# A change to a kernel

A Trainium2 kernel in raw Bass. Each change is traced through the code before it is run; then its result is given, and at the end why.

## The inputs

From the reference program:

~~~python
D_MODEL = 2048
BATCH = 1
SEQ = 256
DEPTH = 1
D_MIX = D_MODEL
SB_HEAD_DIM = 64
SB_WIDTH = D_MIX // 4
SB_HEADS = SB_WIDTH // SB_HEAD_DIM
SSM_WIDTH = D_MIX // 4
SSM_GROUP_CH = 16
SSM_GROUPS = SSM_WIDTH // SSM_GROUP_CH
SSM_STATE = 64
DIFF_WIDTH = D_MIX - SB_WIDTH - SSM_WIDTH
DIFF_HEAD_DIM = 64
DIFF_V_DIM = 2 * DIFF_HEAD_DIM
DIFF_HEADS = DIFF_WIDTH // DIFF_V_DIM
IN_COLS = 3 * SB_WIDTH + SSM_WIDTH + 3 * DIFF_WIDTH
N_GROUPS = 4
EXPERTS_PER_GROUP = 8
N_EXPERTS = N_GROUPS * EXPERTS_PER_GROUP
TOP_K_IN_GROUP = 2
D_EXPERT = D_MODEL // 4
Q_BLOCK = 128
EPS = 1e-6
kernel_name = 'hybrid_sb_s5_diffattn_hmoe'
~~~

The reference program's inputs, by name, type and shape:

~~~text
x: float32 [1, 256, 2048]
norm_mix_g: float32 [1, 2048]
w_in: float32 [1, 2048, 5120]
sb_norm_g: float32 [1, 512]
ssm_lam_re: float32 [1, 32, 64]
ssm_lam_im: float32 [1, 32, 64]
ssm_b_re: float32 [1, 32, 64, 16]
ssm_b_im: float32 [1, 32, 64, 16]
ssm_c_re: float32 [1, 32, 16, 64]
ssm_c_im: float32 [1, 32, 16, 64]
ssm_d: float32 [1, 32, 16]
ssm_log_dt: float32 [1, 32]
ssm_w_glu: float32 [1, 512, 512]
ssm_b_glu: float32 [1, 512]
ssm_norm_g: float32 [1, 512]
diff_lq1: float32 [1, 64]
diff_lk1: float32 [1, 64]
diff_lq2: float32 [1, 64]
diff_lk2: float32 [1, 64]
diff_subln_g: float32 [1, 128]
w_out: float32 [1, 2048, 2048]
norm_ffn_g: float32 [1, 2048]
router_group_w: float32 [1, 2048, 4]
router_group_b: float32 [1, 4]
router_expert_w: float32 [1, 4, 2048, 8]
router_expert_b: float32 [1, 4, 8]
expert_w1: float32 [1, 32, 2048, 512]
expert_w3: float32 [1, 32, 2048, 512]
expert_w2: float32 [1, 32, 512, 2048]
final_norm_g: float32 [2048]
~~~

## The kernel

This version passes the check below. Parts that the changes do not touch are left out, as marked.

~~~python
import concourse.bass as bass
from concourse import mybir
from contextlib import ExitStack
import math
D = 2048
T = 256
P = 128
TB = T // P
DC = D // P
SBW = D // 4
SBH = SBW // 64
SSW = D // 4
SG, SN, SC = SSW // 16, 64, 16
ST = SG * SN // P
DFH = (D - SBW - SSW) // 128
IN_COLS = 3 * SBW + SSW + 3 * (D - SBW - SSW)
NG, EPG = 4, 8
NE = NG * EPG
# ... lines 19 to 23 left out
NEG = -1e30
# ... lines 25 to 27 left out
SLOT = 64
QE = P // SLOT
QG = 4
HG = QG // QE
ITERS = NE // QE
GROUPS = NE // QG
BANKS, BANKS_0 = (0, 1, 5), (1, 5, 6)
PASSES = T // SLOT
EXTRA = 8
ITEMS = NE + EXTRA
BLOCKS = ([("u", 0, 3 * SBW)] + [("sbq", 0, 0), ("sbk", 0, SBW), ("sbv", 0, 2 * SBW)]
          + [(k, i, 3 * SBW + SSW + o * (D - SBW - SSW) + 512 * i)
             for i in range(2) for o, k in enumerate(("dfq", "dfk", "dfv"))])
NB = len(BLOCKS)
OUT_UNITS = [[(8 * half + c, o) for c in range(8)] for o, half in ((0, 0), (1, 0))]
OUT_UNITS += [[(8 + c, o) for c in range(4) for o in (0, 1)], [(c, 2) for c in range(8)],
              [(12 + c, o) for c in range(4) for o in (0, 1)]]
OUT_UNITS += [[(8 * half + c, o) for c in range(8)] for o, half in ((2, 1), (3, 0), (3, 1))]
UNITS_A = 2 * NB + len(OUT_UNITS)
ROWS = 8 * UNITS_A
# ... lines 48 to 63 stand in the diff
          w_glu, b_glu, ssm_norm_g, lq1, lk1, lq2, lk2, subln_g, w_out, norm_ffn_g,
          rg_w, rg_b, re_w, re_b, e_w1, e_w3, e_w2, final_g, out):
    F = mybir.dt.float32
    BF = mybir.dt.bfloat16
# ... lines 68 to 70 left out
    AX = mybir.AxisListType.X
    ds = bass.ds
    ctx = ExitStack()
    with ctx:
        def sb(name, shape, dt=F):
            return ctx.enter_context(nc.sbuf_tensor(name, shape, dt))
        def sem(name):
            return ctx.enter_context(nc.semaphore(name))
# ... lines 79 to 83 left out
        reg_t = sb("reg_t", [P, DC * T])
        reg_y_at = -(-nc.sbuf_base // 32) * 32
        reg_y = sb("reg_y", [P, DC * T])
        R = mybir.dt.float32r
        act_hi = nc.alloc_sbuf_tensor_at("act_hi", [P, DC, T], R, offset=reg_t_at)
        act_x = ring4[:, 2 * UW:3 * UW].rearrange("p (c t) -> p c t", t=T)
        act_lo = nc.alloc_sbuf_tensor_at("act_lo", [P, DC, T], R, offset=ring4_at + 4 * 2 * UW)
# ... lines 91 to 93 left out
        reg_s = sb("reg_s", [P, 4096])
# ... lines 95 to 99 left out
        h_hi = nc.alloc_sbuf_tensor_at("h_hi", [P, TB, DC, P], R, offset=reg_d_at)
        h_lo = nc.alloc_sbuf_tensor_at("h_lo", [P, TB, DC, P], R, offset=reg_d_at + 4 * 4096)
        selS = nc.alloc_sbuf_tensor_at("selS", [P, TB, QG, SLOT], R, offset=reg_s_at + 4 * 3136)
# ... lines 103 to 113 left out
        def v3(ap, b):
            return ap.rearrange("p (a b) -> p a b", b=b)
# ... lines 116 to 153 left out
        ones = sb("ones", [P, P])
# ... lines 155 to 197 left out
        row_used = sem("row_used")
# ... lines 199 to 215 left out
        vchain = sem("vchain")
# ... lines 217 to 254 left out
        nrt = sem("nrt")
        ny = sem("ny")
# ... lines 257 to 278 left out
        rt_sel = sem("rt_sel")
        rt_m = sem("rt_m")
        rt_e = sem("rt_e")
        rk_done = sem("rk_done")
        rk_ready = sem("rk_ready")
        hp_hi = sem("hp_hi")
        hp_lo = sem("hp_lo")
# ... lines 286 to 291 stand in the diff
        e_gev = sem("e_gev")
        e_gs = sem("e_gs")
        e_gsev = sem("e_gsev")
# ... lines 295 to 310 left out
        lg = v3(reg_s[:, 2048:2048 + 2 * 36], 36)
        sel = v3(reg_s[:, 2128:2128 + 2 * NE], NE)
        selb = reg_s[:, 2256:2256 + NE].bitcast(BF).rearrange("p (b e) -> p b e", e=NE)
        x_p = v3(reg_s[:, 2288:2288 + 2 * NE], NE)
        rtmp = reg_s[:, 2352:2352 + 256]
        x_n = reg_s[:, 2768:2768 + NE]
# ... lines 317 to 323 stand in the diff
        x_m = reg_s[:, 2904:2920].rearrange("p (b r q) -> p b r q", b=2, r=2)
        x_w = reg_s[:, 2608:2624].rearrange("p (b r q) -> p b r q", b=2, r=2)
        ids = reg_s[:, 2920:2920 + ITEMS].bitcast(I32)
        c_int = reg_s[:, 2960:2960 + NE].bitcast(I32)
        x_id = reg_s[:, 2640:2640 + ITEMS]
        iota_q = reg_s[:, 3840:3840 + QG * SLOT]
        x_t = v3(reg_t[:, 2048:2048 + ITEMS * NE], NE)
        r_ = lambda o, w: v3(rtmp[:, o:o + 2 * w], w)
        r_gm, r_m1, r_m2, r_mx, r_gs, r_dn, r_w1, r_w2 = (r_(2 * i, 1) for i in range(8))
        r_tp, r_el, r_e1, r_e2, r_s8, r_g8, r_t8 = (r_(16 + 16 * i, EPG) for i in range(7))
# ... lines 334 to 339 stand in the diff
        hs = reg_y[:, 3072:3328]
        hT = v3(reg_y[:, 3328:3584], SLOT)
        h_sq_t = reg_s[:, 0:2048].rearrange("p (k b n) -> p k b n", k=2, b=TB)
        def h_columns(b, k):
            return xt[:, b, 512 * k:512 * k + 512].rearrange("p (q c) -> p c q", c=DC)
# ... lines 345 to 355 left out
        def _(sp):
# ... lines 357 to 367 left out
            def later_parameters():
# ... lines 369 to 372 left out
                for i, r in enumerate((lq1, lk1, lq2, lk2)):
                    sp.dma_start(lamv[:, i, :], r.broadcast_to([P, 64])).then_inc(lq_in, 16)
                for k in range(NG):
                    sp.dma_start(rw[:, :, NG + EPG * k:NG + EPG * (k + 1)],
                                 re_w[:, k].rearrange("l (c p) e -> p (l c) e", p=P)).then_inc(rw_in, 16)
                sp.dma_start(rw[:, :, 0:NG], rg_w.rearrange("l (c p) e -> p (l c) e", p=P)).then_inc(rw_in, 16)
                sp.dma_start(g_rows[:, :], norm_ffn_g.rearrange("l (p c) -> p (l c)", p=P)).then_inc(gr_in, 16)
                sp.dma_start(rbias[:, 0:NG], rg_b.broadcast_to([P, NG])).then_inc(rw_in, 16)
                sp.dma_start(rbias[:, NG:], re_b.rearrange("l g e -> l (g e)").broadcast_to([P, NE])).then_inc(rw_in, 16)
            for n in range(UNITS_A):
                s = n % SLOTS_A
                if n < 2 * NB:
                    c0 = BLOCKS[n // 2][2]
                    src = w_in_u[:, 8 * (n % 2):8 * (n % 2) + 8, c0:c0 + 512]
                else:
                    (c0, o), (c1, o1) = OUT_UNITS[n - 2 * NB][0], OUT_UNITS[n - 2 * NB][-1]
                    src = w_out_u[:, c0:c1 + 1, 512 * o:512 * o1 + 512]
                if n >= SLOTS_A:
                    if 8 * (n - SLOTS_A + 1) <= R0:
                        sp.wait_ge(row_used, 8 * (n - SLOTS_A + 1))
                    else:
                        sp.wait_ge(row_lo, 8 * (n - SLOTS_A + 1) - R0)
                dst = slot(s).rearrange("p (c n) -> p c n", n=src.shape[-1])
                if n == 0:
                    sp.dma_start(dst[:, 0:4, :], src[:, 0:4, :]).then_inc(w0_in, 16)
                    sp.dma_start(dst[:, 4:8, :], src[:, 4:8, :]).then_inc(ring_in[s], 16)
                else:
                    sp.dma_start(dst, src).then_inc(ring_in[s], 16)
                if n == 1:
                    later_parameters()
                if n == 12:
                    sp.wait_ge(sy_used, ST)
                    for b in range(TB):
                        sp.dma_start(xt[:, b, :], x_v[:, b, :]).then_inc(x2_in, 16)
            def item(n_, e):
                for k in range(6):
# ... lines 409 to 411 left out
                    src = w[:, ds(e, 1), k % 2, :, :]
                    sp.dma_start(unit(s) if k < 4 else unit2(s), src.rearrange("p e c n -> p (e c) n")).then_inc(ring_in[s], 16)
# ... lines 414 to 417 left out
            sp.wait_ge(slot_free, (sp.value_load(n_extra[0:1, 0:1], min_val=0, max_val=EXTRA - 1) + NE) * 6 + 1)
            sp.dma_start(fg, final_g.unsqueeze(0).broadcast_to([P, D])).then_inc(fg_in, 16)
# ... lines 420 to 425 left out
        def _(g):
            n = [0]
            def link(ins):
                n[0] += 1
                ins.then_inc(gchain, 1)
                g.wait_ge(gchain, n[0])
            G = nc.gpsimd
# ... lines 433 to 440 left out
            def pick(t, pattern, base, cm, op, fill):
                return G.affine_select(out=t, in_=t, compare_op=op, fill=fill, base=base, pattern=pattern,
                                       channel_multiplier=cm)
            pick(ident_b[:, :], [[-1, P]], 0, 1, ALU.not_equal, 1.0)
            pick(tri_neg[:, :], [[-1, P]], 0, 1, ALU.is_ge, 0.0)
            pick(before_b[:, :], [[1, P]], 0, -1, ALU.is_gt, 0.0)
            pick(mask_b[:, :, :], [[0, 2], [-1, P]], 0, 1, ALU.is_ge, NEG)
            pick(smask_b[:, :], [[1, P]], 0, -1, ALU.is_gt, NEG)
            for k in range(QE):
                link(pick(stack2[:, :], [[-1, SLOT]], -SLOT * k, 1, ALU.not_equal, 1.0))
            link(pick(cmask[:, :], [[-64, 2]], 0, 1, ALU.is_ge, 0.0))
            pick(cmask[:, :], [[64, 2]], 63, -1, ALU.is_ge, 0.0)
            link(G.iota(iota_i, [[1, SLOT]], base=0, channel_multiplier=0))
            G.tensor_copy(iota_s[:, :], iota_i).then_inc(cst, 1)
            G.memset(bnat[:, :, :, :], 0.0).then_inc(b_zero, 1)
# ... lines 456 to 461 left out
            G.memset(ph[:, 0, :, 0:1], 1.0)
            G.memset(ph[:, 1, :, 0:1], 0.0).then_inc(k_zero, 1)
            row = [R0]
            def lows(done):
                while row[0] < min(done + BUFS, ROWS):
# ... lines 467 to 469 left out
                    G.tensor_tensor(w_lo[:, i % BUFS, :], unit(u % SLOTS_A)[:, c, :], w_hi[:, i % BUFS, :], ALU.subtract).then_inc(row_lo, 1)
                    row[0] += 1
                g.wait_ge(row_lo, row[0] - R0)
            def x_low(chunks):
                for c in chunks:
                    g.wait_ge(row_used, R0 - DC + X_ORDER.index(c) + 1)
                    G.tensor_tensor(act_lo[:, c, :], act_x[:, c, :], act_hi[:, c, :], ALU.subtract).then_inc(x_lo, 1)
            g.wait_ge(x_hi, 1)
            x_low(X_ORDER[0:12])
# ... lines 479 to 484 stand in the diff
                    base = 16 * (UNITS_A // SLOTS_A) if s < SLOTS_A else 0
                    g.wait_ge(ring_in[s], e * 16 + base + 16)
                    g.sem_inc(e_in, 1)
            item_landed(0)
            g.wait_ge(rk_ready, 2)
            with g.Fori(1, ITEMS) as i_:
                item_landed(g.value_load(ids[0:1, ds(i_, 1)], min_val=0, max_val=NE - 1))
        @block.scalar
        def _(a):
# ... lines 494 to 509 left out
            def highs(done):
                while row[0] < min(done + BUFS, ROWS):
                    i = row[0]
                    u, c = i // 8, i % 8
                    if c == 0:
                        a.wait_ge(ring_in[u % SLOTS_A], 16 * (u // SLOTS_A + 1))
                    if i - R0 >= BUFS:
                        a.wait_ge(row_used, i - BUFS + 1)
                    A.activation(w_hi[:, i % BUFS, :], unit(u % SLOTS_A)[:, c, :], cp).then_inc(row_hi, 1)
                    row[0] += 1
            def evac(n_):
                kind, i, _c = BLOCKS[n_]
                highs(16 * (n_ + 1))
                a.wait_ge(row_used, 16 * (n_ + 1))
                for k in range(2):
                    src = pj[2 * (n_ % 2) + k]
# ... lines 526 to 539 left out
            a.wait_ge(tr_done, DC // 2)
# ... lines 541 to 544 left out
            def decay(p):
# ... lines 546 to 550 left out
                for i in range(2):
                    j = 2 * p + i
                    last = A.activation(s_rr[p % 2][:, i, 1:T], ones[:, 0:1].broadcast_to([P, T - 1]), cp, scale=scol[:, 0, j:j + 1])
# ... lines 554 to 557 left out
            a.wait_ge(tr_evac_v, DC)
# ... lines 559 to 564 left out
            for p in range(5, ST // 2):
                decay(p)
            evac(3)
            highs(rows_done(Y_STEP[-1]))
            a.wait_ge(s_state, ST // 2)
# ... lines 570 to 572 left out
                A.activation(uT[:, q, :], uT[:, q, :], ACT.Gelu_apprx_tanh).then_inc(gelu_s, 1)
            evac(4)
            highs(rows_done(P_GLU))
            for q in range(4):
# ... lines 577 to 582 stand in the diff
            a.wait_ge(nsum, 1)
            A.activation(rstd_t, at[2][:, 0:T], ACT.Sqrt, scale=1.0 / SSW, bias=lam_s[:, 6:7]).then_inc(nrt, 1)
            for hp in range(SBH // 2):
                p = P_SB + 3 * hp
                highs(rows_done(p))
# ... lines 588 to 591 left out
                if hp == 0:
                    a.wait_ge(nrt, 1)
# ... lines 594 to 596 left out
                highs(rows_done(p + 2))
# ... lines 598 to 603 left out
                highs(rows_done(p + 3))
# ... lines 605 to 609 left out
            a.wait_ge(ny, 1)
            a.wait_ge(sbo_evac, SBH // 2)
            A.activation(nrm_sq[:, :, :], yT[:, 0:4, :], ACT.Square).then_inc(nsq, 1)
            highs(rows_done(P_SBN))
            a.wait_ge(nsum, 2)
            A.activation(rstd_t, at[3][:, 0:T], ACT.Sqrt, scale=1.0 / SBW, bias=lam_s[:, 6:7]).then_inc(nrt, 1)
# ... lines 616 to 630 left out
            def df_roots(k):
                a.wait_ge(nsum, 3 + k)
                a.wait_ge(ny, 2 + k)
                for i in range(2):
# ... lines 635 to 642 stand in the diff
                highs(rows_done(P_DF + 3 * h))
                df_exp(h)
                highs(rows_done(P_DF + 3 * h + 3))
                df_copy(h)
                if h == 2:
                    evac(7)
            df_squares(0)
# ... lines 650 to 670 stand in the diff
                w = slice(512 * k, 512 * k + 512)
                if k >= 2:
                    a.wait_ge(h_sq, k - 1)
                for b in range(TB):
                    last = A.activation(h_sq_t[:, k % 2, b, :], xt[:, b, w], ACT.Square, accum_out=fin[:, 4 * b + k:4 * b + k + 1])
                last.then_inc(h_sq, 1)
            def h_high(k):
                for b in range(TB):
                    A.activation(h_hi[:, b, :, 32 * k:32 * k + 32], h_columns(b, k), cp).then_inc(hp_hi, 1)
            def h_evac(n_):
                a.wait_ge(tr_done, DC // 2 + n_ + 1)
# ... lines 682 to 685 left out
            highs(rows_out(5))
            h_squares(0)
            h_squares(1)
            highs(rows_out(6))
# ... lines 690 to 692 left out
            highs(rows_out(6) + 4)
# ... lines 694 to 697 left out
            highs(rows_out(7))
# ... lines 699 to 701 left out
            highs(rows_out(8))
# ... lines 703 to 708 left out
            a.wait_ge(rt_m, 1)
            A.activation(r_ex, r_xg, ACT.Exp).then_inc(rt_e, 1)
# ... lines 711 to 751 left out
        def _(v):
            V = nc.vector
            n = [0]
            def link(ins):
                n[0] += 1
                ins.then_inc(vchain, 1)
                v.wait_ge(vchain, n[0])
            MAGIC = 1.5 * 2.0 ** 23
            def exp_rows(dst, src, k, f, t, kint):
                link(V.tensor_scalar(dst, src, -87.0, 88.0, ALU.max, ALU.min))
                src = dst
# ... lines 763 to 788 left out
            V.tensor_copy(spar[:, 2, :].rearrange("p (h n) -> p h n", h=2),
                          dt2[:, :].unsqueeze(2).broadcast_to([ST, 2, 64])).then_inc(sp_done, 1)
            v.wait_ge(sT_done, 1)
            V.tensor_copy(sw[:, 0:3, :], at[2][:, 64:64 + 3 * ST].rearrange("p (k j) -> p k j", j=ST)).then_inc(sp_read, 1)
# ... lines 793 to 905 left out
            def s_pair(p):
# ... lines 907 to 933 left out
                V.tensor_tensor(flat[1], s_df[:, 0, 1, :], s_df[:, 1, 0, :], ALU.subtract).then_inc(s_state, 1)
# ... lines 935 to 947 left out
            def norm_four(n_, first, gain):
                v.wait_ge(nrt, n_)
# ... lines 950 to 953 left out
                last.then_inc(ny, 1)
# ... lines 955 to 969 left out
            link(V.tensor_tensor(lam_s[:, 4:5], lam_s[:, 2:3], lam_s[:, 3:4], ALU.subtract))
            link(V.tensor_scalar(lam_s[:, 5:6], lam_s[:, 4:5], LAM_INIT, None, ALU.add))
            link(V.tensor_scalar(g_df, g_df, 1.0 - LAM_INIT, None, ALU.mult))
            def df_max(h):
# ... lines 974 to 976 left out
                mx = dfc[:, h % 2, 8:12]
                for r in range(2):
                    V.reduce_max(mx[:, r:r + 1], df_p0[r], axis=AX)
                    last = V.reduce_max(mx[:, 2 + r:3 + r], df_p1[r], axis=AX)
                link(last)
                V.tensor_scalar(dfc[:, h % 2, 0:4], mx, -1.0, None, ALU.mult).then_inc(d_max, 1)
            def df_norm(h, n_):
                w = slice(T * (h % 4), T * (h % 4 + n_))
                link(V.reciprocal(df_rt[:, w], df_rt[:, w]))
                y_ = yT[:, 8 + h:8 + h + n_, :]
                return V.scalar_tensor_tensor(y_, y_, g_df, v3(df_rt[:, w], T), ALU.mult, ALU.mult)
            def df_diff(h):
# ... lines 989 to 996 left out
                V.scalar_tensor_tensor(df_a[:, 0:P], df_p0[0], ri[:, 0:1], df_t[:, 0:P], ALU.mult, ALU.subtract)
                V.scalar_tensor_tensor(df_a[:, P:3 * P], df_p1[0], ri[:, 2:3], df_t[:, P:3 * P],
                                       ALU.mult, ALU.subtract).then_inc(d_a, 1)
                v.wait_ge(d_tr, h + 1)
# ... lines 1001 to 1011 stand in the diff
                V.tensor_tensor(act_lo[:, w, :], yT[:, w, :], act_hi[:, w, :], ALU.subtract).then_inc(y_lo, 1)
# ... lines 1013 to 1026 stand in the diff
            V.memset(x_cc[:, 0:1], 0.0)
            for k in range(QG):
                V.tensor_scalar(iota_q[:, SLOT * k:SLOT * k + SLOT], iota_s[:, :], float(SLOT * k + 1), None, ALU.add)
            def h_low(k):
                v.wait_ge(hp_hi, TB * (k + 1))
                for b in range(TB):
                    V.tensor_tensor(h_lo[:, b, :, 32 * k:32 * k + 32], h_columns(b, k), h_hi[:, b, :, 32 * k:32 * k + 32],
                                    ALU.subtract).then_inc(hp_lo, 1)
            v.wait_ge(x2_in, 16 * TB)
            for k in range(4):
                v.wait_ge(row_used, rows_out((5, 5, 6, 8)[k]))
# ... lines 1038 to 1040 left out
                if k:
                    h_low(k - 1)
            v.wait_ge(tr_done, DC)
            for k in range(2):
                c = DC - 2 + k
                last = V.tensor_scalar(h_T[:, c, :], pj[3][:, k * T:(k + 1) * T], g_ffn[:, c:c + 1], None, ALU.mult)
            last.then_inc(tr_evac, 1)
# ... lines 1048 to 1055 stand in the diff
            v.wait_ge(rt_done, 1)
            v.wait_ge(rw_in, 16 * 7)
            for b in range(TB):
                last = V.scalar_tensor_tensor(lg[:, b, :], at[0][:, 36 * b:36 * b + 36], rmsc[:, 10 + b:11 + b], rbias[:, :],
                                              ALU.mult, ALU.add)
# ... lines 1061 to 1100 stand in the diff
            def select_slots(g_, nq):
                w = nq * SLOT
                out = [selS[:, b, 0:nq, :].rearrange("p q s -> p (q s)") for b in range(TB)]
                for b in range(TB):
                    last = V.tensor_scalar(out[b], iota_q[:, 0:w], x_r[:, b, 0:1], None, ALU.is_equal)
                step(last, g_, 2)
                for b in range(TB):
                    last = V.scalar_tensor_tensor(out[b], iota_q[:, 0:w], x_r[:, b, 1:2], out[b], ALU.is_equal, ALU.add)
                last.then_inc(e_sel, 1)
            def select_weights(g_, nq):
                o4 = [P, TB, 2, nq]
                d, m, w = (t[:, :, :, 0:nq] for t in (x_d, x_m, x_w))
                base = iota_q[:, 0:nq * SLOT:SLOT].unsqueeze(1).unsqueeze(1).broadcast_to(o4)
                step(V.tensor_tensor(d, x_r.unsqueeze(3).broadcast_to(o4), base, ALU.subtract), g_, 3)
                step(V.tensor_scalar(m, d, 0.0, None, ALU.is_ge), g_, 4)
                step(V.scalar_tensor_tensor(m, d, float(SLOT), m, ALU.is_lt, ALU.mult), g_, 5)
                step(V.tensor_tensor(w, m, x_g.unsqueeze(3).broadcast_to(o4), ALU.mult), g_, 6)
                V.tensor_tensor(rg[:, :, 0:nq, 1], w[:, :, 0, :], w[:, :, 1, :], ALU.add).then_inc(e_selw, 1)
            def first_items():
                V.tensor_copy(c_int, x_c)
                V.tensor_scalar(n_extra, x_e[:, NE - 1:NE], float(NE), None, ALU.subtract).then_inc(rk_ready, 1)
            def item_experts():
                o8 = [P, ITEMS, NE]
                link(V.tensor_tensor(x_t, iota_s[:, 0:ITEMS].unsqueeze(2).broadcast_to(o8), x_e.unsqueeze(1).broadcast_to(o8),
                                     ALU.is_ge))
# ... lines 1126 to 1137 stand in the diff
                V.tensor_tensor(x_g[:, :, 0:1], r_w2, r_dw, ALU.add)
                link(V.tensor_tensor(x_g[:, :, 1:2], r_w1, r_dw, ALU.subtract))
                rms2 = rmsc[:, 10:12].unsqueeze(2)
                V.tensor_copy(rg[:, :, :, 0], rms2.broadcast_to([P, TB, QG]))
                link(V.tensor_tensor(x_g, x_g, rms2.broadcast_to([P, TB, 2]), ALU.mult))
            v.sem_inc(sel_step, 1)
            select_slots(0, QG)
            first_items()
# ... lines 1146 to 1154 stand in the diff
                                    g_rows[:, 2 * m:2 * m + 2].unsqueeze(2).broadcast_to([P, 2, w]), ALU.mult).then_inc(e_gev, 1)
            def v_gates(g_):
                v.wait_ge(e_gs, g_ + 1)
                V.tensor_copy(lamv[:, 3, 0:2 * QG], psb[7][:, 0:2 * QG]).then_inc(e_gsev, 1)
# ... lines 1159 to 1164 left out
            def v_hidden(n_):
                v.wait_ge(e_silu, n_ + 1)
                V.tensor_tensor(hT[:, :, :], v3(psb[2][:, 256:512], SLOT), v3(hs, SLOT), ALU.mult).then_inc(e_h, 1)
            def v_down(n_, q):
                for k in range(4):
                    v.wait_ge(e_yhi, n_ * 4 + k + 1)
                    w = slice(512 * k, 512 * k + 512)
                    last = V.tensor_tensor(y_lo_t[64 * q:64 * q + 64, w], psb[3 + k // 2][64 * (k % 2):64 * (k % 2) + 64, :],
                                           y_hi_t[64 * q:64 * q + 64, w], ALU.subtract)
# ... lines 1174 to 1183 left out
            def next_group(g_, nq):
                step(V.tensor_scalar(x_r, x_r, float(nq * SLOT), None, ALU.subtract), g_, 1)
                select_slots(g_, nq)
                select_weights(g_, nq)
            def v_items(i_, n0, h, nq, first=False):
                if not first:
                    v_add(i_ - 1, (0, 1, 2, 3))
                v_up(n0, QE * h)
                if not first:
                    v_add(i_ - 1, (4, 5))
                v_hidden(n0)
                if first:
# ... lines 1196 to 1203 left out
            def v_group(g_, first=False):
                for h in range(HG):
                    v_items(g_ * HG + h, g_ * QG + QE * h, h, QE, first and h == 0)
                    if h == HG - 1:
                        next_group(g_ + 1, QG)
# ... lines 1209 to 1217 stand in the diff
                v_gather(it, QG)
# ... lines 1219 to 1226 stand in the diff
                    v_gather(x_ + GROUPS, 1)
                    v_gates(x_ + GROUPS)
                    v_items(x_ + ITERS, x_ + NE, 0, 1)
                    next_group(x_ + (GROUPS + 1), 1)
                    v_down(x_ + NE, 0)
            v_add(extra + (ITERS - 1), range(8))
            v.wait_ge(fg_in, 16)
            for b in range(TB):
                v.wait_ge(f_sq, 2 * b + 1)
                link(V.reduce_sum(rmsc[:, 12 + b:13 + b], fin[:, 4 * b:4 * b + 4], axis=AX))
# ... lines 1237 to 1244 left out
        def _(pe):
# ... lines 1246 to 1265 left out
            M(at[3][:, T:2 * T], ones[:, :], rms_d.rearrange("p b t -> p (b t)"), start=True, stop=True).then_inc(rms_mm, 1)
# ... lines 1267 to 1284 left out
            def c_transpose(k):
                if k == 0:
                    pe.wait_ge(c_in, 16 * 4)
                    pe.wait_ge(tr_evac_v, DC)
# ... lines 1289 to 1320 left out
            def project(part):
# ... lines 1322 to 1326 left out
                banks = pj[2 * (n_ % 2):2 * (n_ % 2) + 2]
                for cc in (2 * (part % 8), 2 * (part % 8) + 1):
                    if 16 * n_ + cc < R0:
                        native_row(n_, cc, banks).then_inc(row_used, 1)
# ... lines 1331 to 1342 left out
                    last.then_inc(row_used, 1)
# ... lines 1344 to 1404 left out
            def sb_out(hp):
# ... lines 1406 to 1408 left out
                else:
                    pe.wait_ge(nrt, 1)
# ... lines 1411 to 1416 left out
            def df_scores(h):
                if h == 0:
                    pe.wait_ge(pj_evac, 7)
                    pe.wait_ge(nrt, 2)
                if h == 4:
                    pe.wait_ge(pj_evac, NB - 1)
                    pe.wait_ge(nrt, 3)
# ... lines 1424 to 1441 left out
            def df_out(h):
                pe.wait_ge(d_aT, h + 1)
                if h == 4:
                    pe.wait_ge(pj_evac, NB)
# ... lines 1446 to 1451 left out
            def df_sums(k):
                pe.wait_ge(nsq, 3 + k)
                pe.wait_ge(d_a, 4 * k + 4)
                for i in range(2):
                    last = M(at[i][:, :], ones[:, :], df_sq[:, 512 * i:512 * i + 512], start=True, stop=True)
                last.then_inc(nsum, 1)
            steps = [[] for _i in range(8 * NB)]
# ... lines 1459 to 1462 left out
            for k in range(ST // 2):
                steps[S_STEP[k]].append((s_in, k))
                steps[Y_STEP[k]].append((s_y, k))
            steps[P_GLU].append((glu,))
            steps[P_SB].append((sums4, 1, at[2]))
            for hp in range(SBH // 2):
                p = P_SB + 3 * hp
# ... lines 1470 to 1472 left out
            steps[P_SBN].append((sums4, 2, at[3]))
# ... lines 1474 to 1479 left out
            for part in range(8 * NB):
# ... lines 1481 to 1483 left out
            def out_rows(n_, which=range(8)):
                for i in which:
                    cc, o = OUT_UNITS[n_][i]
                    if cc == 0:
                        pe.wait_ge(*((pj_evac, NB - 1), (pj_evac, NB), (d_y, DFH), (h_add, 2))[o])
                    w = next_row()
                    pe.wait_ge(y_lo, cc // 4 + 1)
                    if n_ >= len(OUT_UNITS) - SLOTS_A and i == 7:
                        pe.sem_inc(slot_free, 1)
                    for b in range(TB):
                        last = products(out_bank(o, b)[:, :], [t[:, cc, b * P:(b + 1) * P] for t in (act_hi, act_lo)], w,
# ... lines 1495 to 1510 stand in the diff
                pe.wait_ge(h_add, TB * (k + 1))
                for m in (2 * k, 2 * k + 1):
                    if m >= 2:
                        pe.wait_ge(tr_evac, m - 1)
                    for k2 in range(2):
                        for b in range(TB):
# ... lines 1517 to 1527 stand in the diff
                if k == 3:
                    last.then_inc(rt_done, 1)
            out_rows(4)
            out_rows(5)
            h_transpose(0)
            out_rows(6, range(0, 4))
            h_transpose(1)
            h_logits(0)
            out_rows(6, range(4, 8))
            h_transpose(2)
            h_logits(1)
# ... lines 1539 to 1546 stand in the diff
                    M(bank[:, :], ident[:, :], rhs, start=True, stop=True)
            keep_clock(4, psb[7], xt[:, 0, 0:512])
            pe.wait_ge(rt_sel, 1)
            M(at[1][:, 0:NE], before_b[:, :], selb[:, 0, :], start=True, stop=True)
            M(at[1][:, NE:2 * NE], before_b[:, :], selb[:, 1, :], start=True, stop=False)
            M(at[1][:, NE:2 * NE], ones_b[:, :], selb[:, 0, :], start=False, stop=True)
            M(at[2][:, 0:NE], ones_b[:, :], selb[:, 0, :], start=True, stop=False)
            M(at[2][:, 0:NE], ones_b[:, :], selb[:, 1, :], start=False, stop=True).then_inc(rk_done, 1)
# ... lines 1555 to 1559 left out
            def gather(g_, nq, banks=BANKS, chunks=range(DC)):
                w = nq * SLOT
                pe.wait_ge(e_sel, g_ + 1)
                for c in chunks:
                    bank, o = psb[banks[c // 2 % 3]], c % 2 * QG * SLOT
                    if c >= 6 and c % 2 == 0:
                        pe.wait_ge(e_gev, g_ * 8 + c // 2 - 2)
                    k = 0
                    for part in (h_hi, h_lo):
                        for b in range(TB):
                            last = M(bank[:, o:o + w], part[:, b, c, :], selS[:, b, 0:nq, :].rearrange("p q s -> p (q s)"),
                                     start=k == 0, stop=k == 3)
                            k += 1
                    if c % 2 == 1:
                        last.then_inc(e_gath, 1)
            def gates(g_, nq):
                pe.wait_ge(e_selw, g_ + 1)
                for q in range(nq):
                    for b in range(TB):
                        for k in range(2):
                            last = M(psb[7][64 * k:64 * k + 64, 2 * q:2 * q + 2], selS[:, b, q, :].bitcast(F), rg[:, b, q, :],
                                     start=b == 0 and q == 0, stop=b == 1, skip_group_check=True)
                last.then_inc(e_gs, 1)
            def up(n_, q, m, halves):
                for half in halves:
                    s = landed(n_, 2 * m + half)
                    for c in range(8):
                        cc = 8 * half + c
                        i = c % 2
                        last = M(psb[m][64 * i:64 * i + 64, :], xeT[half][:, c, 64 * q:64 * q + 64], unit(s)[:, c, :],
                                 start=cc < 2, stop=cc >= DC - 2)
                    last.then_inc(slot_free, 1)
            def turn(n_):
                for m, (ready, src) in enumerate(((e_a1, a1), (e_a3, a3))):
                    pe.wait_ge(ready, n_ + 1)
                    for f in range(EC):
                        last = M(psb[2][:, 256 * m + 64 * f:256 * m + 64 * f + 64], src[:, f * P:(f + 1) * P], stack2[:, :],
# ... lines 1597 to 1616 left out
            def slots_to_rows(i_, h):
                for b in range(TB):
                    last = M(psb[5][:, b * P:b * P + P], selS[:, b, QE * h:QE * h + QE, :].rearrange("p q s -> p (q s)"),
                             ident_r[:, :], start=True, stop=True)
                last.then_inc(e_st, 1)
            def pe_items(i_, g_, n0, h, nq, first=False):
# ... lines 1623 to 1631 stand in the diff
                        pe.wait_ge(e_gsev, g_ + 1)
                    combine(i_ - 1, (0, 1))
                up(n0, QE * h, 1, (0,))
                if not first:
                    combine(i_ - 1, (2, 3))
                up(n0, QE * h, 1, (1,))
                if not first:
                    combine(i_ - 1, (4, 5))
                turn(n0)
                if not first:
# ... lines 1642 to 1644 left out
                if nq == 2:
# ... lines 1646 to 1651 left out
            def pe_group(g_, first=False):
                for h in range(HG):
                    pe_items(g_ * HG + h, g_, g_ * QG + QE * h, h, QE, first and h == 0)
                    if h < HG - 1:
# ... lines 1656 to 1677 stand in the diff
                with pe.Fori(0, extra) as x_:
                    next_gather(x_ + ITERS, x_ + GROUPS, 1)
                    pe_items(x_ + ITERS, x_ + GROUPS, x_ + NE, 0, 1)
            keep_clock(4, psb[0], unit2(slot_of(5))[:, 0, 0:512])
            pe.wait_ge(e_stev, extra + ITERS)
            pe.wait_ge(e_ylo, extra + NE)
# ... lines 1684 to 1708 left out
~~~

## The check

Each version is built for the chip and then run in the instruction-level simulator with its race detector on. The run must end, and the outputs must be finite and agree with the reference within bounds. A version can fail by a data race, a semaphore race, a deadlock, NaN or inf, wrong values, a read of memory that it has not written, or a refusal by the build. The simulator fills memory that was never written with NaN and refuses most reads of bytes that still belong to an earlier tile. The race detector takes semaphore waits and drains, with what follows from them, as order. Queue order serves between TensorE's matmuls and transposes, except in the row-tile case below; on another engine it does not order a compute instruction's write after an earlier compute instruction's read, whatever the distance. It also counts as data races, when nothing orders them, two engines on one PSUM bank and 32-partition quadrant, reads included; two matmuls from different row tiles of one tiling mode into one bank and quadrant; and two Pool instructions in which different Q7 cores both read or both write the same 16 partitions, the cores being counted from each operand's start partition. A wait on an engine's compute instruction covers its earlier compute instructions. Most reads of SBUF or PSUM bytes last written under another tensor's name are refused, padding included.

## Change 1, to the kernel above

~~~diff
--- before.py
+++ after.py
@@ -48,16 +48,18 @@
 BUFS = 4
 def rows_done(part):
     return 2 * (part + 1)
+DF_ROWS = (0, 5, 10, 15, 20)
+DF_SUMS = 22
 def rows_out(n):
     return 8 * (2 * NB + n)
 R0 = 72
 X_ORDER = [(R0 + i) % DC for i in range(DC)]
 P_BT = 4
-S_STEP = [9] + [14 + 27 * k // 10 for k in range(ST // 2 - 1)]
-Y_STEP = [16 + (27 * k + 9) // 10 for k in range(ST // 2)]
+S_STEP = [9] + [15 + 27 * k // 10 for k in range(ST // 2 - 1)]
+Y_STEP = [17 + (27 * k + 9) // 10 for k in range(ST // 2)]
 P_GLU = Y_STEP[-1] + 3
 P_SB = P_GLU + 4
-P_SBN = P_SB + 3 * (SBH // 2) + 1
+P_SBN = P_SB + 3 * (SBH // 2) + 2
 P_DF = P_SBN + 2
 P_DFN = P_DF + 14
 def build(nc, x, norm_mix_g, w_in, sb_norm_g, lam_re, lam_im, b_re, b_im, c_re, c_im, ssm_d, log_dt,
@@ -286,6 +288,7 @@
         id_r = sem("id_r")
         e_in = sem("e_in")
         e_sel = sem("e_sel")
+        sel_clear = sem("sel_clear")
         sel_step = sem("sel_step")
         e_selw = sem("e_selw")
         e_gath = sem("e_gath")
@@ -317,7 +320,7 @@
         x_cc = reg_s[:, 2800:2800 + NE + 1]
         x_c, x_e = x_cc[:, 0:NE], x_cc[:, 1:NE + 1]
         n_extra = reg_s[:, 2872:2873].bitcast(I32)
-        x_sum = v3(reg_s[:, 2874:2876], 1)
+        x_one = reg_s[:, 688:688 + NE]
         x_r = v3(reg_s[:, 2876:2880], 2)
         x_g = v3(reg_s[:, 2880:2884], 2)
         x_d = reg_s[:, 2888:2904].rearrange("p (b r q) -> p b r q", b=2, r=2)
@@ -334,6 +337,14 @@
         r_goh, r_xg, r_ex, r_desc = r_(128, NG), r_(136, 5), r_(146, 5), rtmp[:, 156:164]
         r_big = rtmp[:, 164:228].rearrange("p (b k e) -> p b k e", b=2, e=EPG)
         r_d1, r_d2, r_lt, r_dw = (r_(228 + 2 * i, 1) for i in range(4))
+        q_ = lambda o: reg_s[:, o:o + 64].rearrange("p (b k e) -> p b k e", b=2, e=EPG)
+        k_ = lambda o: reg_s[:, o:o + 8].rearrange("p (b k) -> p b k", b=2)
+        q_t, q_e1, q_e2, q_m, q_s = (q_(64 * i) for i in range(5))
+        k_m1, k_m2, k_d1, k_d2, k_g = (k_(320 + 8 * i) for i in range(5))
+        k_i = k_(720)
+        r_gt = v3(reg_s[:, 360:368], NG)
+        x_pen = [v3(reg_s[:, 368 + 64 * i:432 + 64 * i], NE) for i in range(4)]
+        x_q = v3(reg_s[:, 624:688], NE)
         xeT = [v3(t[:, 0:2048], QG * SLOT) for t in (reg_y, reg_s)]
         a1 = reg_y[:, 2048:2560]
         a3 = reg_y[:, 2560:3072]
@@ -479,6 +490,9 @@
             lows(R0)
             x_low(X_ORDER[12:])
             lows(ROWS)
+            g.wait_ge(hp_hi, 4 * TB)
+            for b in range(TB):
+                G.tensor_tensor(h_lo[:, b, :, 96:128], h_columns(b, 3), h_hi[:, b, :, 96:128], ALU.subtract).then_inc(hp_lo, 1)
             def item_landed(e):
                 for k in range(6):
                     s = slot_of(k)
@@ -577,6 +591,7 @@
                 a.wait_ge(glu_done, 2 * (q // 2) + 2)
                 A.activation(glu_s[:, q, :], at[q // 2][:, (q % 2) * T:(q % 2) * T + T], ACT.Sigmoid,
                              bias=b_gl[:, q:q + 1]).then_inc(glu_sig, 1)
+            highs(rows_done(P_GLU + 2))
             a.wait_ge(glu_y, 1)
             A.activation(nrm_sq[:, :, :], yT[:, 4:8, :], ACT.Square).then_inc(nsq, 1)
             highs(rows_done(P_SB))
@@ -635,8 +650,7 @@
                     last = A.activation(df_rt[:, 512 * i:512 * i + 512], at[i][:, :], ACT.Sqrt, scale=1.0 / P, bias=lam_s[:, 6:7])
                 last.then_inc(nrt, 1)
             def y_high(k):
-                if k == 0:
-                    a.wait_ge(row_used, 16 * NB)
+                a.wait_ge(row_used, 16 * (NB - 1) + 4 * k + 4)
                 a.wait_ge(ny, (2, 1, 3, 4)[k])
                 A.activation(act_hi[:, 4 * k:4 * k + 4, :], yT[:, 4 * k:4 * k + 4, :], cp).then_inc(y_hi, 1)
             for h in range(4):
@@ -650,21 +664,21 @@
             evac(8)
             highs(rows_done(P_DFN))
             df_roots(0)
-            highs(16 * NB)
             y_high(0)
+            highs(16 * NB - 8)
+            y_high(1)
+            highs(16 * NB - 4)
+            y_high(2)
             evac(9)
-            y_high(1)
             for h in range(4, DFH):
-                highs(rows_out(0) + 4 * (h - 4))
+                highs(rows_out(0) + DF_ROWS[h - 4])
                 df_exp(h)
-                highs(rows_out(0) + 4 * (h - 3))
+                highs(rows_out(0) + DF_ROWS[h - 3])
                 df_copy(h)
-                if h == 6:
-                    y_high(2)
             df_squares(1)
-            highs(rows_out(2) + 2)
+            highs(rows_out(0) + DF_SUMS)
             df_roots(1)
-            highs(rows_out(3) + 2)
+            highs(rows_out(0) + DF_SUMS + 6)
             y_high(3)
             def h_squares(k):
                 a.wait_ge(h_add, TB * (k + 1))
@@ -1001,11 +1015,6 @@
                 if h:
                     v.wait_ge(d_pv, h)
                 V.tensor_copy(df_aT, at[2][:, 0:384]).then_inc(d_aT, 1)
-                if h == 4:
-                    v.wait_ge(nrt, 3)
-                    df_norm(0, 2)
-                if h == 5:
-                    df_norm(2, 2).then_inc(ny, 1)
             def y_low(k):
                 v.wait_ge(y_hi, k + 1)
                 w = slice(4 * k, 4 * k + 4)
@@ -1013,14 +1022,16 @@
             for h in range(4):
                 df_max(h)
                 df_diff(h)
+            v.wait_ge(nrt, 3)
+            df_norm(0, 2)
             y_low(0)
+            y_low(1)
+            df_norm(2, 2).then_inc(ny, 1)
             for h in range(4, DFH):
                 df_max(h)
-                if h == 4:
-                    y_low(1)
+                if h == 5:
+                    y_low(2)
                 df_diff(h)
-                if h == 6:
-                    y_low(2)
             v.wait_ge(nrt, 4)
             df_norm(4, 4).then_inc(ny, 1)
             y_low(3)
@@ -1048,8 +1059,8 @@
             v.wait_ge(h_sq, 4)
             link(V.reduce_sum(rmsc[:, 8:10], v3(fin, 4), axis=AX))
             V.tensor_scalar(rmsc[:, 2:4], rmsc[:, 8:10], 1.0 / D, EPS, ALU.mult, ALU.add).then_inc(h_rs, 1)
+            V.memset(x_one, 1.0 - MAGIC)
             link(V.tensor_scalar(r_desc, iota_s[:, 0:EPG], -1.0, float(EPG), ALU.mult, ALU.add))
-            h_low(3)
             v.wait_ge(achain, 2)
             V.reciprocal(rmsc[:, 10:12], rmsc[:, 4:6]).then_inc(h_rs, 1)
             v.wait_ge(h_rs, 2)
@@ -1061,40 +1072,54 @@
             link(last)
             def along(ap, w):
                 return ap.broadcast_to([P, TB, w])
-            def first_hit(dst, src, mx, r_mx, w):
-                link(V.reduce_max(mx, src, axis=AX))
-                link(V.tensor_tensor(r_tp[:, :, 0:w], src, along(mx, w), ALU.is_ge))
-                link(V.tensor_tensor(r_tp[:, :, 0:w], r_tp[:, :, 0:w], r_desc[:, 0:w].unsqueeze(1).broadcast_to([P, TB, w]), ALU.mult))
-                link(V.reduce_max(r_mx, r_tp[:, :, 0:w], axis=AX))
-                link(V.tensor_tensor(dst, r_tp[:, :, 0:w], along(r_mx, w), ALU.is_equal))
             o4 = [P, TB, NG, EPG]
             g4 = r_goh.unsqueeze(3).broadcast_to(o4)
-            def by_group(ap):
-                return ap.unsqueeze(2).broadcast_to(o4)
-            first_hit(r_goh, lg[:, :, 0:NG], r_gm, r_mx, NG)
+            E = lg[:, :, NG:].rearrange("p b (k e) -> p b k e", e=EPG)
+            desc4 = r_desc[:, 0:NG].unsqueeze(1).broadcast_to([P, TB, NG])
+            desc8 = r_desc.unsqueeze(1).unsqueeze(1).broadcast_to(o4)
+            def each(ap):
+                return ap.unsqueeze(3).broadcast_to(o4)
+            V.reduce_max(r_gm, lg[:, :, 0:NG], axis=AX)
+            link(V.reduce_max(k_m1, E, axis=AX))
+            V.tensor_tensor(r_gt, lg[:, :, 0:NG], along(r_gm, NG), ALU.is_ge)
+            link(V.tensor_tensor(q_t, E, each(k_m1), ALU.is_ge))
+            V.tensor_tensor(r_gt, r_gt, desc4, ALU.mult)
+            link(V.tensor_tensor(q_t, q_t, desc8, ALU.mult))
+            V.reduce_max(r_mx, r_gt, axis=AX)
+            link(V.reduce_max(k_d1, q_t, axis=AX))
+            V.tensor_tensor(r_goh, r_gt, along(r_mx, NG), ALU.is_equal)
+            link(V.tensor_tensor(q_e1, q_t, each(k_d1), ALU.is_equal))
+            link(V.scalar_tensor_tensor(q_m, q_e1, NEG, E, ALU.mult, ALU.add))
+            link(V.reduce_max(k_m2, q_m, axis=AX))
+            link(V.tensor_tensor(q_t, q_m, each(k_m2), ALU.is_ge))
+            link(V.tensor_tensor(q_t, q_t, desc8, ALU.mult))
+            link(V.reduce_max(k_d2, q_t, axis=AX))
+            link(V.tensor_tensor(q_e2, q_t, each(k_d2), ALU.is_equal))
+            link(V.tensor_tensor(q_s, q_e1, q_e2, ALU.add))
+            sel4, selb4 = (t.rearrange("p b (k e) -> p b k e", e=EPG) for t in (sel, selb))
+            V.tensor_tensor(selb4, q_s, g4, ALU.mult).then_inc(rt_sel, 1)
             V.tensor_tensor(r_xg[:, :, 0:NG], lg[:, :, 0:NG], along(r_gm, NG), ALU.subtract)
-            link(V.tensor_tensor(r_big, lg[:, :, NG:].rearrange("p b (k e) -> p b k e", e=EPG), g4, ALU.mult))
-            link(V.reduce_sum(r_el, r_big.rearrange("p b k e -> p b e k"), axis=AX))
-            first_hit(r_e1, r_el, r_m1, r_d1, EPG)
-            link(V.scalar_tensor_tensor(r_el, r_e1, NEG, r_el, ALU.mult, ALU.add))
-            first_hit(r_e2, r_el, r_m2, r_d2, EPG)
-            V.tensor_tensor(r_xg[:, :, NG:NG + 1], r_m2, r_m1, ALU.subtract).then_inc(rt_m, 1)
-            link(V.tensor_tensor(r_s8, r_e1, r_e2, ALU.add))
-            sel4, selb4 = (t.rearrange("p b (k e) -> p b k e", e=EPG) for t in (sel, selb))
-            V.tensor_tensor(selb4, by_group(r_s8), g4, ALU.mult).then_inc(rt_sel, 1)
-            link(V.tensor_tensor(sel4, by_group(r_s8), g4, ALU.mult))
+            V.tensor_tensor(k_g, k_m2, k_m1, ALU.subtract)
+            V.tensor_tensor(k_i, k_d1, k_d2, ALU.subtract)
+            link(V.tensor_tensor(sel4, q_s, g4, ALU.mult))
+            BIG = 2.0 ** 20
+            V.tensor_scalar(x_pen[0], sel, BIG, 1.0 - BIG, ALU.mult, ALU.add)
+            V.tensor_scalar(x_pen[1], sel, -BIG, 1.0 + BIG, ALU.mult, ALU.add)
+            V.tensor_tensor(k_g, k_g, r_goh, ALU.mult)
+            link(V.tensor_tensor(k_i, k_i, r_goh, ALU.mult))
             v.wait_ge(rk_done, 1)
             rk = at[1][:, 0:2 * NE].rearrange("p (b e) -> p b e", e=NE)
             cnt = at[2][:, 0:NE]
-            link(V.tensor_scalar(x_n, cnt, float(SLOT), 1.0, ALU.is_gt, ALU.add))
-            for k in range(2, PASSES):
-                link(V.scalar_tensor_tensor(x_n, cnt, float(SLOT * k), x_n, ALU.is_gt, ALU.add))
-            link(V.tensor_tensor_scan(x_e, ones[:, 0:NE], x_n, 0.0, ALU.mult, ALU.add))
-            link(V.scalar_tensor_tensor(x_p, x_c.unsqueeze(1).broadcast_to([P, TB, NE]), float(SLOT), rk, ALU.mult, ALU.add))
-            link(V.scalar_tensor_tensor(x_p, x_p, 1.0, sel, ALU.add, ALU.mult))
-            V.reduce_max(x_r[:, :, 0:1], x_p, axis=AX)
-            link(V.reduce_sum(x_sum, x_p, axis=AX))
-            link(V.tensor_tensor(x_r[:, :, 1:2], x_sum, x_r[:, :, 0:1], ALU.subtract))
+            link(V.tensor_scalar(x_n, cnt, 1.0, 0.5 - (SLOT + 1) / 2 - 0.5, ALU.max, ALU.add))
+            V.tensor_tensor(x_pen[2], rk, x_pen[0], ALU.add)
+            V.tensor_tensor(x_pen[3], rk, x_pen[1], ALU.add)
+            link(V.tensor_scalar(x_n, x_n, 1.0 / SLOT, MAGIC, ALU.mult, ALU.add))
+            link(V.tensor_tensor_scan(x_e, x_one, x_n, 0.0, ALU.add, ALU.add))
+            first = x_c.unsqueeze(1).broadcast_to([P, TB, NE])
+            V.scalar_tensor_tensor(x_p, first, float(SLOT), x_pen[2], ALU.mult, ALU.add)
+            link(V.scalar_tensor_tensor(x_q, first, float(SLOT), x_pen[3], ALU.mult, ALU.add))
+            V.tensor_reduce(x_r[:, :, 0:1], x_p, AX, ALU.max)
+            link(V.tensor_reduce(x_r[:, :, 1:2], x_q, AX, ALU.min))
             def step(ins, g_, k):
                 ins.then_inc(sel_step, 1)
                 v.wait_ge(sel_step, g_ * 6 + k)
@@ -1126,12 +1151,15 @@
                 link(V.reduce_sum(x_id, x_t, axis=AX))
                 V.tensor_scalar(ids, x_id, float(NE - 1), None, ALU.min).then_inc(rk_ready, 1)
             def gates():
+                link(V.reduce_sum(r_xg[:, :, NG:NG + 1], k_g, axis=AX))
+                V.reduce_sum(r_d1, k_i, axis=AX).then_inc(rt_m, 1)
+                v.wait_ge(rt_m, 1)
                 v.wait_ge(rt_e, 1)
                 ex2 = r_ex[:, :, NG:NG + 1]
                 link(V.reduce_sum(r_gs, r_ex[:, :, 0:NG], axis=AX))
                 link(V.scalar_tensor_tensor(r_dn, ex2, 1.0, r_gs, ALU.add, ALU.mult))
                 link(V.reciprocal(r_w1, r_dn))
-                V.tensor_tensor(r_lt, r_d1, r_d2, ALU.is_lt)
+                V.tensor_scalar(r_lt, r_d1, 0.0, None, ALU.is_lt)
                 link(V.tensor_tensor(r_w2, r_w1, ex2, ALU.mult))
                 link(V.tensor_tensor(r_dw, r_w1, r_w2, ALU.subtract))
                 link(V.tensor_tensor(r_dw, r_dw, r_lt, ALU.mult))
@@ -1146,9 +1174,9 @@
             v.sem_inc(e_h, 1)
             v.sem_inc(e_acc, 1)
             v.wait_ge(gr_in, 16)
-            def v_gather(g_, nq, banks=BANKS):
+            def v_gather(g_, nq, banks=BANKS, ms=range(DC // 2)):
                 w = nq * SLOT
-                for m in range(DC // 2):
+                for m in ms:
                     v.wait_ge(e_gath, g_ * 8 + m + 1)
                     V.tensor_tensor(xeT[m // 4][:, 2 * (m % 4):2 * (m % 4) + 2, 0:w],
                                     v3(psb[banks[m % 3]][:, :], QG * SLOT)[:, :, 0:w],
@@ -1209,9 +1237,10 @@
                     v_second(g_ * QG + QE * h, h)
                     if h < HG - 1:
                         v_down(g_ * QG + QE * h + 1, 1)
-            v_gather(0, QG, BANKS_0)
+            v_gather(0, QG, BANKS_0, range(0, 5))
             gates()
             select_weights(0, QG)
+            v_gather(0, QG, BANKS_0, range(5, DC // 2))
             v_gates(0)
             v_group(0, first=True)
             with v.Fori(1, GROUPS) as it:
@@ -1219,8 +1248,8 @@
                 v_gates(it)
                 v_down(it * QG - 1, 1)
                 v_group(it)
+            V.memset(selS[:, :, 1, :].bitcast(F), 0.0).then_inc(sel_clear, 1)
             v_down(NE - 1, 1)
-            V.memset(selS[:, :, 1, :].bitcast(F), 0.0)
             extra = v.value_load(n_extra[0:1, 0:1], min_val=0, max_val=EXTRA - 1)
             with v.If(extra > 0):
                 with v.Fori(0, extra) as x_:
@@ -1495,16 +1524,18 @@
                                         cc == 0, cc == DC - 1)
                     last.then_inc(row_used, 1)
             df_scores(4)
+            def out_span(a_, b_):
+                for r in range(a_, b_):
+                    out_rows(r // 8, (r % 8,))
             for h in range(4, DFH):
-                out_rows((h - 4) // 2, range(4 * (h % 2), 4 * (h % 2) + 4))
+                out_span(DF_ROWS[h - 4], DF_ROWS[h - 3])
                 df_tr(h)
                 if h + 1 < DFH:
                     df_scores(h + 1)
                 df_out(h)
-            out_rows(2, range(0, 2))
+            out_span(DF_ROWS[-1], DF_SUMS)
             df_sums(1)
-            out_rows(2, range(2, 8))
-            out_rows(3)
+            out_span(DF_SUMS, 32)
             pe.wait_ge(ny, 4)
             pe.sem_inc(slot_free, 2)
             def h_transpose(k):
@@ -1517,11 +1548,11 @@
                             c = 2 * m + k2
                             last = TR(pj[2 + m % 2][:, k2 * T + b * P:k2 * T + b * P + P], xt[:, b, c * P:(c + 1) * P], ident[:, :])
                     last.then_inc(tr_done, 1)
-            def h_logits(k):
+            def h_logits(k, which=range(4)):
                 pe.wait_ge(tr_evac, 2 * k + 2)
                 if k == 0:
                     pe.wait_ge(rw_in, 16 * 7)
-                for c in range(4 * k, 4 * k + 4):
+                for c in (4 * k + i for i in which):
                     for b in range(TB):
                         last = M(at[0][:, 36 * b:36 * b + 36], h_T[:, c, b * P:(b + 1) * P], rw[:, c, :],
                                  start=c == 0 and b == 0, stop=c == DC - 1, skip_group_check=True)
@@ -1539,8 +1570,9 @@
             out_rows(7)
             pe.wait_ge(row_used, ROWS)
             pe.sem_inc(slot_free, 2)
-            h_logits(2)
+            h_logits(2, (0, 1))
             h_transpose(3)
+            h_logits(2, (2, 3))
             h_logits(3)
             def keep_clock(n_, bank, rhs):
                 for _i in range(n_):
@@ -1623,9 +1655,7 @@
                 if h == 0:
                     pe.wait_ge(e_gev, g_ * 8 + 8)
                 up(n0, QE * h, 0, (1,) if first else (0, 1))
-                if first:
-                    gates(0, QG)
-                else:
+                if not first:
                     pe.wait_ge(e_stev, i_)
                     pe.wait_ge(e_ylo, n0)
                     if h == 0:
@@ -1656,22 +1686,24 @@
                         second_down(g_ * QG + QE * h + 1)
             def next_gather(i_, g_, nq):
                 pe.wait_ge(e_stev, i_)
-                gather(g_, nq)
+                gather(g_, QG)
                 pe.wait_ge(e_acc, i_ * 8 - 7)
                 gates(g_, nq)
             keep_clock(4, psb[7], xt[:, 0, 0:512])
             pe.wait_ge(hp_lo, 4 * TB)
             pe.wait_ge(id_r, 1)
-            gather(0, QG, BANKS_0, range(0, DC // 2))
+            gather(0, QG, BANKS_0, range(0, 10))
             pe.wait_ge(e_gev, 4)
             up(0, 0, 0, (0,))
-            gather(0, QG, BANKS_0, range(DC // 2, DC))
+            gather(0, QG, BANKS_0, range(10, DC))
+            gates(0, QG)
             pe_group(0, first=True)
             with pe.Fori(1, GROUPS) as it:
                 next_gather(it * HG, it, QG)
                 second_down(it * QG - 1)
                 pe_group(it)
             second_down(NE - 1)
+            pe.wait_ge(sel_clear, 1)
             pe.wait_ge(rk_ready, 1)
             extra = pe.value_load(n_extra[0:1, 0:1], min_val=0, max_val=EXTRA - 1)
             with pe.If(extra > 0):
~~~

### Trace

1. Hunks in diff order.
 - Constants: `DF_ROWS`, `DF_SUMS`; `S_STEP`, `Y_STEP` and `P_SBN` move one step.
 - New semaphore `sel_clear`.
 - `x_sum` becomes `x_one` = `reg_s[688:720]`.
 - New router temporaries in `reg_s`: `q_*` 0:320, `k_m1..k_g` 320:360, `k_i` 720:728, `r_gt` 360:368, `x_pen` 368:624, `x_q` 624:688.
 - Pool takes over the subtraction of `h_low(3)`, incrementing `hp_lo`.
 - ACT gains `highs(rows_done(P_GLU + 2))`; `y_high` waits and positions change.
 - Vector moves `df_norm` and `y_low`, memsets `x_one` and drops `h_low(3)`.
 - The router is rewritten per group; x_n, x_e, x_p and x_r get new arithmetic.
 - `gates()` now reduces `k_g` and `k_i`; `v_gather` takes `ms`; the group 0 call splits at m = 5 around `gates()`.
 - The `selS` memset moves earlier.
 - PE: `out_span`, split `h_logits(2)`, `gather(g_, QG)` for extras, split at chunk 10, `gates(0)` moved, wait on `sel_clear`.

2. Output rows and y chunks: can they deadlock? NB = 10. `y_high(k)` waits `row_used` 144 + 4k + 4: 148, 152, 156, 160. Before k = 1, `highs(152)` stages up to row 156; before k = 2, `highs(156)` stages up to row 160. Rows 144+4k..147+4k read activation chunks 4k..4k+3, so the overwrite follows its readers. `y_high(2)` needs `ny` 3 from `df_norm(2, 2)`, which Vector issues after `y_low(1)`, which needs only `y_hi` 2. PE rows 0..4 use cc 0..4 (`y_lo` 2, available before the h loop). Rows 8..15 are (c, 1); row 8 waits `pj_evac` 10, supplied by `evac(9)` before ACT's h loop. Rows 16..21 need `y_lo` 3, which Vector gives at h = 5. Row 24 is (0, 2) and waits `d_y`, after `df_sums(1)`. No cycle closes in the printed lines.

3. Pool's h_lo. `g.wait_ge(hp_hi, 4 * TB)` waits for all eight high parts. PE waits `hp_lo` at 8, the total of six Vector and two Pool increments, so no subset meets it. Older readers of those bytes depend on ACT waits that are left out.

4. Are the new router temporaries free when first written? `h_sq_t` is `reg_s[0:2048]`, written by ACT. `V.memset(x_one, ...)` and everything after it stand behind `v.wait_ge(h_sq, 4)`, which covers all four squares. All these are views of `reg_s`, so the name rule is met.

5. Router values. `q_t` holds descending indices where E equals the group maximum; its maximum picks the first hit, `q_m` lowers that hit by NEG, and a second pass repeats. Multiplying by `r_goh` keeps the chosen group. Each dependent pair is separated by a `link`, which covers the unlinked instruction before it too. `k_i` = d1 − d2, so its sign after the sum replaces `is_lt(d1, d2)`. Equal to the old result.

6. Counts. x_n = (max(cnt, 1) − 32.5) / 64 + MAGIC. cnt 1 gives −0.49, rounded to 0; 64 gives 0.49, 0; 65 gives 0.51, 1; 256 gives 3.49, 3. The scan adds 1 − MAGIC and then MAGIC + r; both are integers with magnitude below 2^24, so the state advances exactly by 1 + r = ceil(cnt/64). The penalties are 1 for selected and ∓2^20 + 1 otherwise; maximum and minimum return the two positions. Correct.

7. The split around `gates()`. The new order on Vector is
 `v_gather(0, QG, BANKS_0, range(0, 5))`
 `gates()`.
 The destination is `xeT[m // 4][:, 2 * (m % 4):2 * (m % 4) + 2, 0:w]` with w = 256. For m = 0..3 that is `reg_y`. For m = 4 it is `xeT[1]`, i.e. `reg_s[:, 0:2048]` viewed as eight rows of 256; rows 0:2 are columns 0:512.
 Does anything live there still? `gates()` begins with `link(V.reduce_sum(r_xg[:, :, NG:NG + 1], k_g, axis=AX))`. `k_g` is the fifth of `k_(320 + 8 * i)`, so columns 352:360, inside 0:512. `k_i` at 720 is outside, and m = 5 (columns 512:1024) comes only after `gates()`. Nothing between the router and `gates()` copies `k_g` elsewhere. So m = 4 overwrites live data.

8. Is that write ordered with the read? The m = 4 `tensor_tensor` ends in `.then_inc(e_gev, 1)`, and the very next Vector instruction is the `reduce_sum` of `k_g`. Vector has no wait on `e_gev` or `vchain` between them; the preceding wait, `e_gath` at 5, is for PE's matmul and is met before the write is issued. The Trainium skill's VectorE page warns that the pipeline drain does not make a same-engine read after write safe without a semaphore. The detector takes only waits and drains as order here, so write and read of columns 352:360 stand unordered. This holds on every schedule, since it is program text on one queue.

9. Consequence if the race were ignored: the sum would be over gathered, gain-scaled activations instead of m2 − m1. `r_ex` would then be the exponential of that, and both gate weights would be wrong for most tokens. So the numbers fail as well, but only at the comparison.

10. PE start. Chunks 0..9 need `e_gev` up to 2, then `up(0, 0, 0, (0,))` needs 4; Vector gives 5 before `gates()`. `gates(0, QG)` on PE waits `e_selw`, given by `select_weights(0, QG)`, then Vector does m = 5..7. No hang here; bank 0 stays outside BANKS_0 = (1, 5, 6).

11. The `selS` memset. It follows `next_group(8, QG)`, whose select writes precede waited steps, so write after write is ordered. PE's wide extra gather reads q = 1 only after `pe.wait_ge(sel_clear, 1)`. q = 2, 3 hold old finite selections, and the extra columns are not read by `v_gather(..., 1)` or by `up` with q = 0. Closes.

12. Weighing. Steps 2 to 6, 10 and 11 give no fault in the printed lines. Step 7 is certain: the m = 4 gather destroys `k_g` before its only reader. It is met first as an unordered Vector write and Vector read of `reg_s[352:360]`, in the first group, before outputs exist; wrong gates would be second. The forecast is a data race.

Verdict before the run: it fails with a data race (chance of passing: 3 in 100).

### Result

The version failed with a data race.

~~~text
RaceCondition: Single-core race (core 0)
READ(reg_s) without proper synchronization with prior op WRITE(reg_s) which is DVE instruction #477, but this READ is only synchronized with DVE instructions through #474.
Prior Instruction I-2291 : DVE TensorTensor wait:S[e_gath]>=5 out=[dt.float32@reg_s_set:[[4096, 128], [1, 512]]] in=[dt.float32@ps45_set+512:[[1024, 128], [1, 512]], dt.float32@g_rows_set+8:[[16, 128], [1, 2], [0, 256]]] op=AluOpType.mult  update:S[e_gev]++1
Current Instruction I-2292 : DVE TensorReduce out=[dt.float32@reg_s_set+2492:[[4096, 128], [5, 2]]] in=[dt.float32@reg_s_set+352:[[4096, 128], [4, 2], [1, 4]]] op=AluOpType.add axis=AxisListType.X  update:S[vchain]++1
~~~

## Trying a fix

Steps 7 and 8 found it: DVE write I-2291 (m = 4, reg_s 0:512) and DVE read I-2292 at reg_s+352, `k_g`, known only through #474. A repair is to put `k_g` outside 0:512; 728:736, beside `k_i`, preserves its values and keeps the split, whereas a wait alone would not.

~~~diff
--- before.py
+++ after.py
@@ -341,6 +341,6 @@
         k_ = lambda o: reg_s[:, o:o + 8].rearrange("p (b k) -> p b k", b=2)
         q_t, q_e1, q_e2, q_m, q_s = (q_(64 * i) for i in range(5))
-        k_m1, k_m2, k_d1, k_d2, k_g = (k_(320 + 8 * i) for i in range(5))
-        k_i = k_(720)
+        k_m1, k_m2, k_d1, k_d2 = (k_(320 + 8 * i) for i in range(4))
+        k_i, k_g = k_(720), k_(728)
         r_gt = v3(reg_s[:, 360:368], NG)
         x_pen = [v3(reg_s[:, 368 + 64 * i:432 + 64 * i], NE) for i in range(4)]
~~~

Columns 728:736 lie in the squares area, free after `h_sq` 4, and the gather reaches them only at m = 5, after `gates()` has read both `k_g` and `k_i` behind `link` and the `rt_m` wait. No count changes. The other temporaries in 0:512 are last read before linked instructions of the router. What remains is a second fault that the first one hid, in the extra items or the moved normalisations, whose lines are partly left out. Chance of passing: 84 in 100.

The patched version passed the check.

The pass confirms that moving `k_g` to 728:736 removes the conflict; the patched version was not run on a chip. The check met no second fault behind the first. This cures the fault: m = 4 no longer covers the value, and m = 5 follows `gates()`. It adds no wait and keeps the split. That no left-out view claims those columns rests on the run. Splitting at m = 4 would also serve by the printed waits, with one gather fewer ahead of `gates()` (not run).

## Why change 1 failed

The rule comes from the check and the message: a Vector read needs a wait or a drain instruction that covers an earlier Vector write of the same bytes. A value must also outlive every overwrite before its last reader. In the kernel before the change, `r_m2` minus `r_m1` went straight into `r_xg` in `rtmp`, out of the gather's reach.

On a chip the gate weights would be harmed: by the code, whatever the gather has written replaces m2 − m1, and the VectorE page says the drain makes no same-engine read after write safe.

The trace in hindsight. Steps 7 and 8 decided it. Two details are false. Step 1 has `S_STEP`, `Y_STEP` and `P_SBN` move one step, but the first `S_STEP` entry stays 9, and `P_SBN` moves two, one in its own formula and one through `P_SB`; no finding rests on it. The other is in step 6: "1 + r = ceil(cnt/64)". For cnt 0 the `max` with 1 gives r = 0 and an advance of 1, while ceil is 0; the old code also gave 1, so its finding stands. Step 9's wrong gate weights are cured by the same move, since the patched version keeps the value until it is read. Its pass also bears out, for the simulator and on the paths that the run took, the findings of steps 2 to 5, 10 and 11 and the result of step 6; step 11's extra gather runs only if `extra` is above 0, which nothing printed shows. Step 3 left older readers to omitted lines.

To carry over. When a reader is deferred or a gather is split around it, compare the columns of each temporary it still reads with every buffer the earlier part writes, same-engine writes included. Check that the value survives as well as that a wait or a drain instruction orders the two accesses.
